# A change to a kernel

A Trainium2 kernel in Tile. Each change is traced through the code before it is run; then its result is given, and at the end why.

## The inputs

From the reference program:

~~~python
D_MODEL = 1024
BATCH = 1
SEQ = 1024
DEPTH = 1
MEM_LEN = 256
EPS = 1e-6
GLA_HEADS = 4
GLA_DK = 64
GLA_DV = 128
GLA_RANK = 16
GLA_TAU = 16.0
GLA_CHUNK = 64
SWA_HEADS = 8
SWA_KV_HEADS = 2
SWA_DH = 64
WINDOW = 128
REL_BUCKETS = 32
REL_MAX_DIST = 128
CROSS_HEADS = 4
CROSS_DH = D_MODEL // CROSS_HEADS
D_FF = 2816
CONV_WIDTH = 3
GLA_KW = GLA_HEADS * GLA_DK
GLA_VW = GLA_HEADS * GLA_DV
SWA_QW = SWA_HEADS * SWA_DH
SWA_KVW = SWA_KV_HEADS * SWA_DH
D_MIX = GLA_VW + SWA_QW
IN_SPLITS = (GLA_KW, GLA_KW, GLA_VW, GLA_VW, GLA_RANK, SWA_QW, SWA_KVW, SWA_KVW)
D_IN = 2320
kernel_name = "hybrid_gla_swa_parallel_heads"
_drawn_inputs = setup_inputs
def setup_inputs(seed: int = 0) -> dict:
    key = jax.random.key(seed)
    ks = jax.random.split(key, 24)
    f32 = jnp.float32
    def nrm(k, shape, scale):
        return jax.random.normal(k, shape, f32) * scale
    def gain(k, shape):
        return 1.0 + 0.02 * jax.random.normal(k, shape, f32)
    return {
        "x": nrm(ks[0], (BATCH, SEQ, D_MODEL), 1.0),
        "mem": nrm(ks[1], (BATCH, MEM_LEN, D_MODEL), 1.0),
        "norm_mix": gain(ks[2], (DEPTH, D_MODEL)),
        "w_in": nrm(ks[3], (DEPTH, D_MODEL, D_IN), D_MODEL ** -0.5),
        "w_alpha": nrm(ks[4], (DEPTH, GLA_RANK, GLA_KW), GLA_RANK ** -0.5),
        "b_alpha": nrm(ks[5], (DEPTH, GLA_KW), 0.1),
        "gla_gain": gain(ks[6], (DEPTH, GLA_DV)),
        "rel_bias": nrm(ks[7], (REL_BUCKETS, SWA_HEADS), 0.5),
        "sinks": nrm(ks[8], (DEPTH, SWA_HEADS), 0.5),
        "w_out": nrm(ks[9], (DEPTH, D_MIX, D_MODEL), D_MIX ** -0.5),
        "norm_cross": gain(ks[10], (DEPTH, D_MODEL)),
        "norm_mem": gain(ks[11], (DEPTH, D_MODEL)),
        "w_q_c": nrm(ks[12], (DEPTH, D_MODEL, D_MODEL), D_MODEL ** -0.5),
        "w_k_c": nrm(ks[13], (DEPTH, D_MODEL, D_MODEL), D_MODEL ** -0.5),
        "w_v_c": nrm(ks[14], (DEPTH, D_MODEL, D_MODEL), D_MODEL ** -0.5),
        "w_o_c": nrm(ks[15], (DEPTH, D_MODEL, D_MODEL), D_MODEL ** -0.5),
        "norm_ffn": gain(ks[16], (DEPTH, D_MODEL)),
        "w_up": nrm(ks[17], (DEPTH, D_MODEL, 2 * D_FF), D_MODEL ** -0.5),
        "conv_w": nrm(ks[18], (DEPTH, CONV_WIDTH, 2 * D_FF), CONV_WIDTH ** -0.5),
        "conv_b": nrm(ks[19], (DEPTH, 2 * D_FF), 0.01),
        "w_down": nrm(ks[20], (DEPTH, D_FF, D_MODEL), D_FF ** -0.5),
        "norm_final": gain(ks[21], (D_MODEL,)),
    }
def setup_inputs(seed=0):
    import zlib
    import numpy as np
    out = dict(_drawn_inputs(seed))
    spreads = {}
    factors = {'norm_mix': 3.032,
     'b_alpha': 2.792,
     'gla_gain': 6.208,
     'sinks': 28.939,
     'norm_cross': 8.0,
     'norm_mem': 8.0,
     'norm_ffn': 12.017,
     'conv_b': 24.029,
     'norm_final': 7.523}
    for name, (base, spread) in spreads.items():
        noise = np.random.default_rng([zlib.crc32(name.encode()), seed]).standard_normal(out[name].shape)
        drawn = base * np.exp(spread * noise) if base else spread * noise
        out[name] = __import__('jax').numpy.asarray(drawn.astype(out[name].dtype))
    for name, factor in factors.items():
        out[name] = (out[name] * factor).astype(out[name].dtype)
    return out
~~~

## The kernel

This version passes the check below. Parts that the changes do not touch are left out, as marked.

~~~python
# ... lines 1 to 3 stand in the diff
import concourse.bass as bass
import concourse.tile as tile
from concourse import mybir
from concourse.masks import make_identity
F32 = mybir.dt.float32
F32R = mybir.dt.float32r
BF16 = mybir.dt.bfloat16
I32 = mybir.dt.int32
AF = mybir.ActivationFunctionType
ALU = mybir.AluOpType
PSUM = bass.MemoryType.PSUM
DRAM = bass.MemoryType.DRAM
P = 128
T = 1024
D = 1024
NT = T // P
NK = D // P
MEM = 256
DFF = 2816
NJ = DFF // P
EPS = 1e-6
BUCKETS = 32
NREL = 383
NW = 6
NPLAIN = 3
# ... lines 29 to 31 left out
def rel_onehot():
    m = np.zeros((BUCKETS + 1, NREL), np.float32)
    for i in range(NREL):
# ... lines 35 to 37 left out
        elif n < 16:
# ... lines 39 to 43 left out
class Layer:
    def __init__(self, ctx, tc, a, out):
        self.tc, self.nc, self.a, self.out = tc, tc.nc, a, out
        e = ctx.enter_context
        self.const = e(tc.tile_pool(name="const", bufs=1))
        self.tiny = e(tc.tile_pool(name="tiny", bufs=3))
        self.dram = e(tc.tile_pool(name="dram", bufs=1, space=DRAM))
# ... lines 51 to 55 left out
    def pool(self, name, side="left"):
        with self.tc.tile_pool(name=name, bufs=1, side=side, reuse_waits="tile") as p:
            yield lambda tag, shape=(P, T), dt=F32, bufs=1: p.tile(list(shape), dt, name=self.name(tag), tag=tag,
                                                                  bufs=bufs)
    def wslot(self, s, shape=(P, NK, P)):
        return self.wnew("w", shape, F32R, NW)
    def stage(self, shape=(P, NK, P)):
        return self.wnew("st", shape, F32, 3)
    def small(self, s, shape, dt=F32, bufs=3):
        return self.tiny.tile(list(shape), dt, name=self.name(s), tag=s, bufs=bufs)
    def bc_tile(self, s):
        return self.const.tile([P, T], F32, name=self.name(s), tag="bc", bufs=1)
    @contextmanager
    def banks(self, **roles):
# ... lines 70 to 72 left out
    def bank(self, role):
        return self.psum.tile([P, 512], F32, name=self.name("ps" + role), tag=role, bufs=self.roles[role])
    def split(self, src, hi, lo, gain=None):
        nc = self.nc
        if gain is None:
            h = nc.scalar.copy(out=hi, in_=src)
            l = nc.vector.tensor_tensor(out=lo, in0=src, in1=hi.bitcast(F32), op=ALU.subtract)
        else:
            h = nc.scalar.mul(out=hi, in_=src, mul=gain)
            l = nc.vector.scalar_tensor_tensor(out=lo, in0=src, scalar=gain, in1=hi.bitcast(F32),
                                               op0=ALU.mult, op1=ALU.subtract)
        return h, l
    def load(self, pieces, shape=(P, NK, P), alloc=None, parts=1, gains=None):
# ... lines 86 to 90 left out
        hi, lo = alloc("wh", shape), alloc("wl", shape)
# ... lines 92 to 95 left out
    def fetch(self, pieces, shape=(P, NK, P)):
        st = self.stage(shape)
        for dst, src in pieces:
# ... lines 99 to 103 left out
    def load_cols(self, w, c0, gains=None):
        return self.load(self.columns(w, c0), gains=gains)
    def mm3(self, out, lh, ll, rh, rl, start, stop):
        mm = self.nc.tensor.matmul
        mm(out, lhsT=lh, rhs=rh, start=start, stop=False)
        mm(out, lhsT=lh, rhs=rl, start=False, stop=False)
        mm(out, lhsT=ll, rhs=rh, start=False, stop=stop)
    def proj_t(self, w, act, evac, order=range(NK), role="F"):
        hi, lo = w
        order = list(order)
        for h in range(2):
            ps = self.bank(role)
            for k in order:
                xh, xl = act(k, h)
                self.mm3(ps, hi[:, k], lo[:, k], xh, xl, k == order[0], k == order[-1])
            evac(slice(512 * h, 512 * h + 512), ps)
    @staticmethod
    def whole(tiles):
        return lambda k, h: tuple(t[:, 512 * h:512 * h + 512] for t in tiles[k])
    def rsqrt(self, dst, ssq, n, width):
        nc = self.nc
        for f in self.rsqrt_steps(dst, ssq, n, width):
            f()
    def rsqrt_steps(self, dst, ssq, n, width):
        nc = self.nc
        v = self.small("rs_v", [P, 8])[:, :width]
        t = self.small("rs_t", [P, 8])[:, :width]
        y = self.small("rs_y", [P, 8])[:, :width]
        def guess():
            nc.vector.tensor_scalar(out=v, in0=ssq, scalar1=1.0 / n, scalar2=EPS, op0=ALU.mult, op1=ALU.add)
            nc.scalar.activation(out=t, in_=v, func=AF.Ln)
            nc.scalar.activation(out=y, in_=t, func=AF.Exp, scale=-0.5)
        def newton():
            nc.vector.tensor_tensor(out=t, in0=y, in1=y, op=ALU.mult)
            nc.vector.tensor_tensor(out=t, in0=t, in1=v, op=ALU.mult)
            nc.vector.tensor_scalar(out=t, in0=t, scalar1=-0.5, scalar2=1.5, op0=ALU.mult, op1=ALU.add)
            nc.vector.tensor_tensor(out=dst, in0=y, in1=t, op=ALU.mult)
        return guess, newton
    def sumsq(self, src, acc, n):
        junk = self.const.tile([P, T], BF16, name=self.name("junk"), tag="junk", bufs=1)
        self.nc.scalar.activation(out=junk[:, :n], in_=src, func=AF.Square, accum_out=acc)
    def broadcast_rows(self, cols, bc, halves=(0, 1), role="O"):
        nc = self.nc
        for h in halves:
            ps = self.bank(role)
            for i in range(4):
# ... lines 150 to 155 stand in the diff
        for i in range(NT):
            nc.tensor.matmul(ps[:, i:i + 1], lhsT=sq[:, i * P:(i + 1) * P], rhs=self.ones[:, 0:1],
                             start=True, stop=True)
        r = self.small("rstd", [P, NT])
        self.rsqrt(r, ps[:, :NT], D, NT)
        return r
    def act_set(self, s, after):
        with self.tc.issue_after(after.ins):
            self.nc.scalar.preload_act_table_set(s)
    def constants(self):
        nc, a, const = self.nc, self.a, self.const
        nc.scalar.preload_act_table_set(EXP_LN)
        self.ident = const.tile([P, P], F32, name="ident")
        make_identity(nc, self.ident)
        self.ones = const.tile([P, P], F32, name="ones")
        nc.vector.memset(self.ones, 1.0)
        rows = [("norm_mix", a["norm_mix"], 8), ("norm_mem", a["norm_mem"], 8), ("norm_cross", a["norm_cross"], 8),
                ("norm_ffn", a["norm_ffn"], 8), ("gla_gain", a["gla_gain"], 1), ("conv_b", a["conv_b"], 44),
                ("cw0", a["conv_w"][:, 0], 44), ("cw1", a["conv_w"][:, 1], 44), ("cw2", a["conv_w"][:, 2], 44)]
        self.vec = const.tile([P, 2 * P], F32, name="vec")
        self.col = {}
        self.vec_rows = rows
        self.vec_at = 0
    def vectors(self, group, new, queue):
        nc, base = self.nc, self.vec_at
        v = new("vrows", [P, P], bufs=2)
        at = 0
        for nm, src, n in group:
            queue.dma_start(out=v[at:at + n, :], in_=src.rearrange("o (n p) -> (o n) p", p=P))
            self.col[nm] = base + at
            at += n
        ps = self.bank("O")
        nc.tensor.transpose(ps[:, :at], v[:at, :], self.ident[:at, :at])
        nc.vector.tensor_copy(out=self.vec[:, base:base + at], in_=ps[:, :at])
        self.vec_at += at
# ... lines 191 to 202 left out
    def v(self, nm, i=0):
        c = self.col[nm] + i
        return self.vec[:, c:c + 1]
    def swa_bias(self, new):
# ... lines 207 to 212 left out
        ps = self.bank("O")
# ... lines 214 to 223 left out
        src = skew[:, 127:127 + P * (NREL - 1)].rearrange("h (q i) -> q h i", i=NREL - 1)
# ... lines 225 to 229 left out
        ps = self.bank("O")
# ... lines 231 to 238 left out
    def memory_rows(self):
        nc, a = self.nc, self.a
        rows = []
# ... lines 242 to 253 left out
    def memory_transposed(self, rows, new):
        nc = self.nc
        parts = [[new("wg", [P, 3, MEM], F32R, 8) for _ in range(2)] for _ in range(3)]
# ... lines 257 to 267 left out
    def memory_parts(self, new):
# ... lines 269 to 273 left out
        weights, banks, keys = {}, [], []
        def room():
            return new("la", [P, 2, 512], F32R, 2)
# ... lines 277 to 285 left out
        def prepare(n):
            if n < 8:
                c, k = 2 * (n // 4), 2 * (n % 4)
                shape, pieces = (P, 2, 512), [(lambda t: t, wv[:, k:k + 2, 256 * c:256 * c + 512])]
            else:
                shape, pieces = (P, NK, P), self.columns(a["w_k_c"][0], (n - 8) * P)
# ... lines 292 to 332 left out
        for k, (hi, lo) in enumerate(self.x):
# ... lines 334 to 353 left out
    def row_tile(self, i, weights, evac, role="F"):
        n, hs, ls = weights
        ps = self.bank(role)
# ... lines 357 to 365 left out
        def evac(i, ps):
            r = self.rstd[:, i:i + 1]
            nc.scalar.mul(out=self.ga[:, i], in_=ps[:, 0:16], mul=r)
            for d, c in ((self.sv, 16), (self.gva, 144)):
                nc.vector.tensor_scalar(out=d[:, i], in0=ps[:, c:c + P], scalar1=r, scalar2=None, op0=ALU.mult)
# ... lines 371 to 391 left out
        self.rstd = self.const.tile([P, NT], F32, name="rstd_x")
# ... lines 393 to 411 left out
        with self.tc.manual_schedule(engines={e.PE, e.DVE, e.Activation}):
# ... lines 413 to 440 left out
        def evac(i, ps):
            self.nc.vector.tensor_scalar(out=self.gvb[i // 2][:, i % 2], in0=ps[:, :n],
                                         scalar1=self.rstd[:, i:i + 1], scalar2=None, op0=ALU.mult)
        ps = [self.bank(r) for r in "FFS"]
# ... lines 445 to 462 left out
        for _ in self.cols_parts(t, w, scale):
# ... lines 464 to 466 left out
        hi, lo = w
# ... lines 468 to 479 left out
        for tiles, tag, c0, n, scale in ((self.gk, "gk", 256, 2, 1.0), (self.gq, "gq", 0, 2, 0.125),
                                         (self.gr, "gr", 1024, 4, 1.0)):
# ... lines 482 to 488 left out
        self.sq = []
# ... lines 490 to 502 left out
        nc.scalar.copy(out=wal, in_=wf)
# ... lines 504 to 510 left out
        at = new("prob", [96, T], F32R, 4)
        halves = [slice(0, 512), slice(512, 1024)]
# ... lines 513 to 556 left out
        nc.scalar.copy(out=self.ke[:, g].rearrange("p i c -> p (i c)"), in_=pk)
# ... lines 558 to 566 left out
        parts = self.cols_gla(keep)
# ... lines 568 to 592 left out
        def parts(*which):
            for n in which:
                out[n] = multiply(n)
# ... lines 596 to 604 left out
        with self.tc.manual_schedule(engines={mybir.EngineType.DVE, mybir.EngineType.Activation}):
# ... lines 606 to 678 left out
        ps = [self.bank("S").rearrange("p (q t v) -> p q t v", q=2, t=2) for _ in range(2)]
# ... lines 680 to 687 left out
    def gla_states(self, i, state, ps, new, between=None):
# ... lines 689 to 717 left out
        mm = self.nc.tensor.matmul
# ... lines 719 to 733 left out
    def gla_norm(self, po, new, after=None):
# ... lines 735 to 767 left out
    def gla_split(self, i, gated):
        sl = slice((i % 4) * P, (i % 4 + 2) * P)
        for u in range(2):
            hi, lo = self.og[u][i // 4]
            self.split(gated[u], hi[:, :, sl], lo[:, :, sl])
    def swa(self, new, fill):
        nc = self.nc
        self.ow_d = self.dram.tile([2, 2, 2, P, T], F32, name="ow_d")
        with self.tc.manual_schedule(engines={mybir.EngineType.PE}):
            probs, last = self.swa_softmax(0, new)
            for b in range(NT):
                done = probs
                if b < NT - 1:
                    probs, last = self.swa_softmax(b + 1, new)
# ... lines 782 to 790 left out
    def swa_softmax(self, b, new):
# ... lines 792 to 795 left out
        ps = [[self.bank("S").rearrange("p (t k) -> p t k", t=2) for _ in range(2)] for _ in range(2)]
# ... lines 797 to 803 left out
        for u in range(2):
# ... lines 805 to 813 left out
            us = slice(4 * u, 4 * u + 4)
# ... lines 815 to 817 left out
            for n in range(4):
                last = nc.scalar.activation(out=prob[:, n, :nk], in_=prob[:, n, :nk], func=AF.Exp,
# ... lines 820 to 822 left out
            last = nc.scalar.activation(out=es, in_=es, func=AF.Exp)
# ... lines 824 to 843 left out
    def swa_values(self, b, pts, new):
# ... lines 845 to 854 left out
        for s, t in enumerate(ow):
            for u in range(2):
                dst = self.ow_d[s, u, b // 4].rearrange("p (t q) -> p t q", t=2)[:, :, (b % 4) * P:(b % 4 + 1) * P]
                src = t[:, 256 * u:256 * u + 256].bitcast(F32).rearrange("p (t q) -> p t q", t=2)
                nc.gpsimd.dma_start(out=dst, in_=src)
    def swa_mix(self):
        for h in range(2):
            for u in range(2):
                hi, lo = (self.xnew("x", [P, 2, 512], F32R, 16) for _ in range(2))
                for t in range(2):
                    self.mix[4 + 2 * u + t, h] = (hi[:, t], lo[:, t])
                for s, t in enumerate((hi, lo)):
                    self.nc.sync.dma_start(out=t.bitcast(F32).rearrange("p t q -> p (t q)"), in_=self.ow_d[s, u, h])
                    yield
    def mix_out(self, new, hcnew):
        nc, a = self.nc, self.a
        w = a["w_out"][0]
        self.h1_d = self.dram.tile([NK, P, T], F32, name="h1_d")
        self.hc = []
        ss = self.bc_tile("ss")
        for j in range(NK):
            c = slice(j * P, (j + 1) * P)
            pieces = [(lambda t: t[:, 0:4], w[0:512, c].rearrange("(kt p) c -> p kt c", p=P))]
            for g in range(2):
                pieces.append((lambda t, g=g: t[64 * g:64 * g + 64, 4:8],
                               w[512 + 256 * g:768 + 256 * g, c].rearrange("(kt p) c -> p kt c", p=64)))
            if j % 2 == 0:
                self.hc.append(self.act_pair(hcnew))
            def evac(sl, ps, j=j):
                res = new("res", [P, 512], bufs=3)
                nc.gpsimd.dma_start(out=res, in_=self.xt_d[j, :, sl])
                hi, lo = self.hc[j // 2][sl.start // 512]
                self.add_residual(ps, res, ss[:, sl], j == 0, hi[:, j % 2], lo[:, j % 2], self.v("norm_cross", j), new)
                nc.gpsimd.dma_start(out=self.h1_d[j, :, sl], in_=res)
            with self.tc.issue_after(self.turned.ins), self.tc.issue_after(self.scaled.ins):
                self.proj_t(self.load(pieces), lambda k, h: self.mix[k, h], evac, order=(4, 5, 6, 7, 0, 1, 2, 3))
        self.ss_cross = ss
    @staticmethod
    def act_pair(new):
        return [Layer.act_part(new, h) for h in range(2)]
    @staticmethod
    def act_part(new, h):
        return tuple(new(f"act{h}", [P, 2, 512], F32R, 8) for _ in range(2))
    @staticmethod
    def paired(acts):
        return lambda k, h: tuple(t[:, k % 2] for t in acts[k // 2][h])
    def add_residual(self, ps, res, ss, first, hi, lo, gain, new):
        nc = self.nc
        nc.vector.tensor_tensor(out=res, in0=ps, in1=res, op=ALU.add)
        if hi is not None:
            self.split(res, hi, lo, gain)
        if first:
            nc.scalar.activation(out=ss, in_=res, func=AF.Square)
        else:
# ... lines 909 to 915 stand in the diff
        self.oc = []
        act = self.paired(self.hc)
        for h in range(4):
            q = [(new("q", dt=F32R, bufs=8), new("q", dt=F32R, bufs=8)) for _ in range(2)]
            kt = new("kv", [P, 2, 2, MEM], F32R, 4)
            vm = new("kv", [P, 2, 2, MEM], F32R, 4)
            nc.sync.dma_start(out=kt.bitcast(F32).rearrange("p s d m -> p (s d m)"), in_=self.k_d[h])
            nc.sync.dma_start(out=vm.bitcast(F32).rearrange("p s d m -> p (s d m)"), in_=self.v_d[h])
            for d in range(2):
                def evac(sl, ps, d=d):
                    self.split(ps, q[d][0][:, sl], q[d][1][:, sl])
                self.proj_t(self.load_cols(a["w_q_c"][0], (2 * h + d) * P), act, evac)
                if h == d == 0:
                    rc = self.rstd_of_sum(self.ss_cross)
# ... lines 930 to 937 stand in the diff
                        tk = slice((2 * g + i) * P, (2 * g + i + 1) * P)
                        for d in range(2):
                            self.mm3(ps[:, i], q[d][0][:, tk], q[d][1][:, tk], kt[:, 0, d], kt[:, 1, d],
                                     d == 0, d == 1)
                    mx = self.small("cmx", [P, 2])
                    nc.vector.tensor_reduce(out=mx, in_=ps, axis=mybir.AxisListType.X, op=ALU.max)
                    nc.vector.tensor_tensor(out=mx, in0=mx, in1=nrs[:, 2 * g:2 * g + 2], op=ALU.mult)
                    pr = cpnew("cp", [P, 2, MEM], bufs=3)
                    den = self.small("cden", [P, 2])
                    for i in range(2):
                        nc.scalar.activation(out=pr[:, i], in_=ps[:, i], func=AF.Exp, bias=mx[:, i:i + 1],
                                             scale=rs[:, 2 * g + i:2 * g + i + 1], accum_out=den[:, i:i + 1])
                    nc.vector.reciprocal(out=den, in_=den)
                    for i in range(2):
                        nc.vector.tensor_scalar(out=pr[:, i], in0=pr[:, i], scalar1=den[:, i:i + 1], scalar2=None,
                                                op0=ALU.mult)
                    pt = self.bank("T").rearrange("p (k q) -> p k q", k=2)
                    for k in range(2):
# ... lines 956 to 1015 stand in the diff
        self.s = [[] for _ in range(4)]
        for q in range(4):
            x0, x1 = self.h2[q], self.h2[4 + q]
            tt(out=x1[:, t1], in0=x0[:, t1], in1=x1[:, t1], op=ALU.add)
            tt(out=x0[:, t1], in0=x0[:, t0], in1=x0[:, t1], op=ALU.subtract)
            tt(out=x0[:, t0], in0=x1[:, t1], in1=x0[:, t0], op=ALU.subtract)
            tt(out=x1[:, t0], in0=x1[:, t0], in1=x0[:, t0], op=ALU.subtract)
            for n, t in enumerate((x1[:, t1], x0[:, t0], x0[:, t1], x1[:, t0])):
                self.s[n].append(t)
    def ffn_split_sums(self, hcnew, which):
        for n, half in which:
            parts = [self.act_part(hcnew, half) for _ in range(2)]
            dst = [(t[0][:, q], t[1][:, q]) for t in parts for q in range(2)]
            for src, (hi, lo) in zip(self.s[n - 1], dst):
                self.split(src, hi, lo)
            self.s[n - 1] = dst
# ... lines 1032 to 1068 stand in the diff
        b11, b21, b22, t1, t2, t3, t4 = weights
        s1, s2, s3, s4 = self.s
        def product(ps, b, a, first):
            for q in range(4):
                for n, (l, r) in enumerate(((0, 0), (0, 1), (1, 0))):
                    nc.tensor.matmul(ps, lhsT=b[l][:, q], rhs=a[q][r], start=first and q == 0 and n == 0,
                                     stop=first and q == 3 and n == 2, skip_group_check=not first)
        ug, uv = new("uy", bufs=4), new("uy", bufs=4)
        v1, u2, u3 = (xnew("c", [P, 512], bufs=4) for _ in range(3))
        p1, p6, p5 = (self.bank("FS"[j % 2]) for _ in range(3))
        t0, t1s = slice(0, 512), slice(512, 1024)
        product(p1, b11, self.ab[0, 0], True)
        nc.scalar.copy(out=v1, in_=p1)
        product(p6, t2, s2, True)
        tt(out=u2, in0=p6, in1=v1, op=ALU.add)
        product(p1, b21, self.ab[0, 1], False)
        nc.scalar.copy(out=ug[:, t0], in_=p1)
        product(p6, t3, s3, False)
        tt(out=u3, in0=p6, in1=v1, op=ALU.add)
        product(p5, t1, s1, True)
        tt(out=uv[:, t1s], in0=p5, in1=u3, op=ALU.add)
        product(p1, t4, self.ab[1, 1], True)
        tt(out=ug[:, t1s], in0=p1, in1=u3, op=ALU.add)
        product(p5, b22, s4, False)
        tt(out=uv[:, t0], in0=p5, in1=u2, op=ALU.add)
        return ug, uv
    def conv(self, u, j, new):
# ... lines 1096 to 1098 left out
        for s, nm in ((1, "cw1"), (2, "cw0")):
            nc.vector.scalar_tensor_tensor(out=y[:, s:], in0=u[:, :T - s], scalar=self.v(nm, j), in1=y[:, s:],
                                           op0=ALU.mult, op1=ALU.add)
        return y
    def ffn_up(self, j, us, new):
        nc = self.nc
        yg = self.conv(us[0], j, new)
        yv = self.conv(us[1], NJ + j, new)
        last = nc.scalar.activation(out=yg, in_=yg, func=AF.Silu)
        nc.vector.tensor_tensor(out=yg, in0=yg, in1=yv, op=ALU.mult)
        nc.gpsimd.dma_start(out=self.g_d[j], in_=yg)
        return last
    def down_loads(self, pre, hcnew):
# ... lines 1112 to 1117 left out
        def fetch(x, key, k, tile, count):
            x[key][k:k + count] = [tile[:, q] for q in range(count)]
            if x is a:
                src = self.g_d[n * key[1] + k:n * key[1] + k + count, :, 512 * key[0]:512 * key[0] + 512]
                src = src.rearrange("k p t -> p k t")
            else:
                src = self.a["w_down"][0, (n * key[0] + k) * P:(n * key[0] + k + count) * P,
# ... lines 1125 to 1139 left out
    def ffn_down(self, pre, hcnew):
        nc, n = self.nc, NJ // 2
        tt = nc.vector.tensor_tensor
        sub, add, mult = ALU.subtract, ALU.add, ALU.mult
        a, b, blocks, ends, stream = self.down_loads(pre, hcnew)
        a11, a12, a21, a22 = a[0, 0], a[0, 1], a[1, 0], a[1, 1]
        b11, b12, b21, b22 = b[0, 0], b[0, 1], b[1, 0], b[1, 1]
# ... lines 1147 to 1152 left out
        def operand(src, new=None):
# ... lines 1154 to 1159 left out
        def product(ps, left, right, first, before=(), later=(), ops=(), tail=1, end=None):
            lows = {}
            def step(i, k, g, w):
                tk = slice(i * P, (i + 1) * P)
                for m, (l, r) in enumerate(((0, 0), (0, 1), (1, 0))):
                    nc.tensor.matmul(ps[i], lhsT=g[:, l, tk], rhs=w[:, r], start=first and k == 0 and m == 0,
                                     stop=first and k == n - 1 and m == 2, skip_group_check=not first)
            ops, later = list(ops), list(later)
            srcs = [None] * len(ops)
            def more(k):
                while len(srcs) <= min(k + 1, n - 1):
                    srcs.append((left(len(srcs)), right(len(srcs))))
                if len(ops) <= k < n:
                    new = pre if tail > 3 and k == n - 1 else None
                    ops.append(tuple(operand(t, new) for t in srcs[k]))
                    lows[k] = self.low
            more(0)
            for f in before:
                f()
            more(AHEAD - 1)
            for k in range(n):
                if k < n - tail:
                    for i in range(4):
                        step(i, k, *ops[k])
                elif k == n - tail:
                    for q in range(k, n):
                        more(q)
                    if end:
                        for f in later:
                            f()
                        end(lambda i: [step(i, q, *ops[q]) for q in range(n - tail, n)])
                        break
                    for i in range(4):
                        for q in range(k, n):
                            step(i, q, *ops[q])
                more(k + AHEAD)
                cut = len(later) // (n - k) if k < n - 1 else len(later)
                for f in later[:cut]:
                    f()
                later = later[cut:]
            return lows
# ... lines 1201 to 1229 left out
        def finish(t, r, done, dc, todo, tc, queue=nc.gpsimd):
# ... lines 1231 to 1233 left out
            def two():
                sl = slice(512 * tc, 512 * tc + 512)
# ... lines 1236 to 1273 left out
        def s1(k):
# ... lines 1275 to 1279 left out
        late = [half_row(c12[i], c11[i], i, 0) for i in range(4)]
        y = [self.bank(r) for r in "FSFS"]
        product(y, s1, lambda k: b11[k], True, done)
        def t2(k):
# ... lines 1284 to 1290 left out
        before = [snapshot(x[i], c22[i], 4 + i, 1) for i in range(4)]
# ... lines 1292 to 1298 left out
        def s4(k):
# ... lines 1300 to 1306 left out
        def end(bank):
            with self.tc.manual_schedule(engines={mybir.EngineType.PE, mybir.EngineType.DVE,
# ... lines 1309 to 1311 left out
                rows = [finish(i, factors[i][0], c11[i], 0, c12[i], 1, nc.scalar if i == 3 else nc.gpsimd)
                        for i in range(4)]
                for i in range(4):
# ... lines 1315 to 1317 left out
                    _, (_, guess, newton) = factors[i]
                    guess()
                    newton()
                    rows[i][0]()
                rows[3][1]()
        product(y, s4, lambda k: b22[k], False, [half_row(x[i], c21[i], 4 + i, 0) for i in range(4)], later, tail=4,
                end=end)
    def run(self):
        self.mix = {}
        wstack, psums = ExitStack(), ExitStack()
        self.wnew = wstack.enter_context(self.pool("wpool", "right"))
        xs = ExitStack()
        with xs:
            self.xnew = xs.enter_context(self.pool("xpool", "right"))
            with self.pool("keep") as keep:
                psums.enter_context(self.banks(F=2, S=4, O=2))
# ... lines 1334 to 1340 left out
                    self.swa_bias(new)
                    self.gla_gates(keep, new)
                    self.cols_swa(new)
                    self.save_x(new)
                    self.gate_silu(self.swa(new, self.swa_fill(keep)))
                    first = self.row_weights([(640, 384)], range(4))
                with self.pool("p2") as new, self.tc.manual_schedule(engines={mybir.EngineType.PE}):
                    n, hs, ls = self.row_weights([(640, 384)], range(4, NK), lambda s, sh: new("wg", sh, F32R, 8))
                    rows = self.memory_rows()
                    self.rows_b(new, (n, first[1] + hs, first[2] + ls), self.memory_transposed(rows, new))
                    prepare, multiply = self.memory_parts(new)
                    xs.close()
                    self.xnew = xs.enter_context(self.pool("mix", "right"))
                    self.gla(new, prepare, multiply)
            hcs, o8s = ExitStack(), ExitStack()
            hcs.enter_context(self.pool("shift"))("shift", [P, 304])
            hcnew = hcs.enter_context(self.pool("hc"))
            o8 = o8s.enter_context(self.pool("o8"))
            with self.pool("p3") as new:
                self.mix_out(new, hcnew)
# ... lines 1361 to 1379 stand in the diff
                            self.ffn_sums()
                        silu = self.ffn_up(j - 1, us, new)
                        us = self.up_plain(weights, new)
                    self.ffn_split_sums(hcnew, ((2, 0), (1, 0)))
                    weights = self.up_weights(NPLAIN, wnew)
                    self.ffn_split_sums(hcnew, ((3, 1), (4, 1)))
                    silu = self.ffn_up(NPLAIN - 1, us, new)
                pre = pres.enter_context(self.pool("pre"))
                with self.pool("xy") as xnew:
                    for j in range(NPLAIN, NJ):
                        if j > NPLAIN:
                            weights = self.up_weights(j, wnew)
                        us = self.up_winograd(j, weights, new, xnew)
                        if j == NJ - 1:
                            down = self.ffn_down(pre, hcnew)
                            next(down)
                        silu = self.ffn_up(j, us, new)
            self.act_set(EXP_LN, silu)
            with wstack, hcs, pres, self.pool("res") as self.dnew:
                list(down)
_INS = ["x", "mem", "norm_mix", "w_in", "w_alpha", "b_alpha", "gla_gain", "rel_bias", "sinks", "w_out",
        "norm_cross", "norm_mem", "w_q_c", "w_k_c", "w_v_c", "w_o_c", "norm_ffn", "w_up", "conv_w", "conv_b",
        "w_down", "norm_final"]
def build(shapes):
    import concourse.bacc as bacc
    nc = bacc.Bacc("TRN2", target_bir_lowering=False, num_devices=1, dynamic_dma_scratch_size=1024)
    a = {n: nc.dram_tensor(f"in_{n}_dram", s, F32, kind="ExternalInput").ap() for n, s in shapes.items()}
    out = nc.dram_tensor("out_0_dram", (1, T, D), F32, kind="ExternalOutput").ap()
    with tile.TileContext(nc) as tc, ExitStack() as ctx:
        Layer(ctx, tc, a, out).run()
    return nc
def kernel(**inputs):
    from concourse.bass_utils import run_bass_kernel_spmd
    arrays = {n: np.ascontiguousarray(inputs[n]) for n in _INS}
    arrays["onehot"] = rel_onehot()
    nc = build({n: v.shape for n, v in arrays.items()})
    r = run_bass_kernel_spmd(nc, [{f"in_{n}_dram": v for n, v in arrays.items()}], core_ids=[0])
    return r.results[0]["out_0_dram"]
~~~

## The check

Each version is built for the chip and then run in the instruction-level simulator with its race detector on. The run must end, and the outputs must be finite and agree with the reference within bounds. A version can fail by a data race, a semaphore race, a deadlock, NaN or inf, wrong values, a read of memory that it has not written, or a refusal by the build. The simulator fills memory that was never written with NaN and refuses most reads of bytes that still belong to an earlier tile. Tile gives a tile its slot at its first write; tiles of one tag take their slots in the order in which the code first writes them, while other ready work may be reordered; a deadlock over slots is found when the kernel is built.

## Change 1, to the kernel above

~~~diff
--- before.py
+++ after.py
@@ -1,3 +1,4 @@
+import itertools
 import math
 from contextlib import ExitStack, contextmanager
 import numpy as np
@@ -150,6 +151,13 @@
                 nc.tensor.matmul(ps[:, i * P:(i + 1) * P], rhs=self.ident, start=True, stop=True,
                                  lhsT=cols[:, 4 * h + i:4 * h + i + 1].to_broadcast([P, P]))
             nc.scalar.copy(out=bc[:, 512 * h:512 * h + 512], in_=ps)
+    def rstd_half(self, r, sq, half):
+        ps = self.bank("O")
+        for i in range(4 * half, 4 * half + 4):
+            self.nc.tensor.matmul(ps[:, i:i + 1], lhsT=sq[:, i * P:(i + 1) * P], rhs=self.ones[:, 0:1],
+                                  start=True, stop=True)
+        sl = slice(4 * half, 4 * half + 4)
+        self.rsqrt(r[:, sl], ps[:, sl], D, 4)
     def rstd_of_sum(self, sq):
         nc = self.nc
         ps = self.bank("O")
@@ -909,7 +917,63 @@
             sq = new("sq", [P, 512], bufs=2)
             nc.scalar.activation(out=sq, in_=res, func=AF.Square)
             nc.vector.tensor_tensor(out=ss, in0=ss, in1=sq, op=ALU.add)
-    def cross(self, new, cpnew, o8):
+    def out_operands(self, new, hcnew):
+        tt = self.nc.vector.tensor_tensor
+        t0, t1 = slice(0, 512), slice(512, 1024)
+        x0, x1 = self.oc[:4], self.oc[4:]
+        self.wo = {n: [None] * 4 for n in ("a11", "a12", "a22", "s1", "s2", "s3", "s4")}
+        def pair(n, q):
+            if n in ("a11", "a12"):
+                return tuple(hcnew("act0", [P, 2, 512], F32R, 8) for _ in range(2))
+            if n in ("a22", "s3"):
+                return tuple(hcnew("act1", [P, 2, 512], F32R, 8) for _ in range(2))
+            tag, bufs = ("kv", 4) if n == "s4" else ("q", 8)
+            return tuple(new(tag, [P, 2, 512], F32R, bufs) for _ in range(2))
+        def split(n, q, tiles, sl):
+            hi, lo = pair(n, q)
+            for i in range(2):
+                self.split(tiles[q + i][:, sl], hi[:, i], lo[:, i])
+                self.wo[n][q + i] = (hi[:, i], lo[:, i])
+        def sums(q, out, x, y, op):
+            for i in (q, q + 1):
+                tt(out=out(i), in0=x(i), in1=y(i), op=op)
+        a11, a21 = (lambda i: x0[i][:, t0]), (lambda i: x0[i][:, t1])
+        a12, a22 = (lambda i: x1[i][:, t0]), (lambda i: x1[i][:, t1])
+        def combine(q, late):
+            sums(q, a22, a21, a22, ALU.add)
+            yield
+            sums(q, a21, a11, a21, ALU.subtract)
+            sums(q, a11, a22, a11, ALU.subtract)
+            yield
+            split("s2", q, x0, t0)
+            yield
+            split("s3", q, x0, t1)
+            yield
+            sums(q, a12, a12, a11, ALU.subtract)
+            yield
+            if late:
+                split("s1", 0, x1, t1)
+                split("s1", 2, x1, t1)
+            split("s4", q, x1, t0)
+            yield
+        def early():
+            for q in (0, 2):
+                split("a11", q, x0, t0)
+                yield
+            split("a12", 0, x1, t0)
+            yield
+            split("a22", 0, x1, t1)
+            yield
+            yield from combine(0, False)
+        def middle():
+            split("a12", 2, x1, t0)
+            yield
+        def late():
+            split("a22", 2, x1, t1)
+            yield
+            yield from combine(2, True)
+        return early, middle, late
+    def cross(self, new, cpnew, o8, hcnew):
         nc, a = self.nc, self.a
         rs = self.small("rs16", [P, NT], bufs=1)
         nrs = self.small("nrs16", [P, NT], bufs=1)
@@ -930,8 +994,17 @@
                     nc.vector.tensor_scalar(out=rs, in0=rc, scalar1=1.0 / 16, scalar2=None, op0=ALU.mult)
                     nc.vector.tensor_scalar(out=nrs, in0=rc, scalar1=-1.0 / 16, scalar2=None, op0=ALU.mult)
             oc = [o8("o8", bufs=8) for _ in range(2)]
+            side = iter(())
+            if h == 3:
+                self.oc += oc
+                early, middle, late = self.out_operands(new, hcnew)
+                side = early()
             for n in range(2):
                 pth, ptl = new("pt", [P, 2, 512], F32R, 4), new("pt", [P, 2, 512], F32R, 4)
+                if h == 3 and n == 1:
+                    weights = self.out_weights(0, new)
+                    next(weights)
+                    side = itertools.chain(side, middle())
                 for g in range(2 * n, 2 * n + 2):
                     ps = self.bank("S").rearrange("p (i k) -> p i k", i=2)
                     for i in range(2):
@@ -956,60 +1029,140 @@
                         for i in range(2):
                             nc.tensor.transpose(pt[:, k, i * P:(i + 1) * P], pr[:, i, k * P:(k + 1) * P], self.ident)
                     sl = slice(256 * (g % 2), 256 * (g % 2) + 256)
-                    self.split(pt, pth[:, :, sl], ptl[:, :, sl])
+                    marks = self.split(pt, pth[:, :, sl], ptl[:, :, sl])
+                    for _ in range(4):
+                        next(side, None)
                 for d in range(2):
                     ps = self.bank("O")
                     c = slice(P * d, P * d + P)
                     for k in range(2):
                         self.mm3(ps, vm[:, 0, k, c], vm[:, 1, k, c], pth[:, k], ptl[:, k], k == 0, k == 1)
                     nc.scalar.copy(out=oc[d][:, 512 * n:512 * n + 512], in_=ps)
-            self.oc += oc
-    def cross_out(self, new, sqnew, o8, hcnew):
-        nc, a = self.nc, self.a
-        sp = []
-        for t, (tag, bufs) in zip(self.oc, [("q", 8)] * 4 + [("kv", 4)] * 2 + [("pt", 4)] * 2):
-            hi, lo = new(tag, dt=F32R, bufs=bufs), new(tag, dt=F32R, bufs=bufs)
-            self.split(t, hi, lo)
-            sp.append((hi, lo))
+            if h < 3:
+                self.oc += oc
+        for _ in side:
+            pass
+        rest = late()
+        for _ in range(2):
+            next(rest)
+        with self.tc.issue_after(marks[0].ins), self.tc.issue_after(marks[1].ins):
+            weights = next(weights)
+        for _ in rest:
+            pass
+        return weights
+    def out_weights(self, j, new):
+        def room(tag, shape, dt, bufs):
+            return new("pt", [P, 2, 512], F32R, 4).rearrange("p a c -> p (a c)").rearrange("p (k c) -> p k c", c=P)
+        def halves():
+            t = room(None, None, None, None)
+            return iter((t[:, 0:4], t[:, 4:8]))
+        return self.block_weights(self.a["w_o_c"][0], 2 * j * P, (2 * j + 1) * P, room, halves)
+    def out_pair(self, j, weights, h, tmp, role, order, between):
+        nc = self.nc
+        tt, mm = nc.vector.tensor_tensor, nc.tensor.matmul
+        b11, b21, b22, w1, w2, w3, w4 = weights
+        left = dict(zip("1234567", (b11, b21, b22, w4, w1, w2, w3)))
+        right = dict(zip("1234567", (self.wo[n] for n in ("a11", "a12", "s4", "a22", "s1", "s2", "s3"))))
+        banks = [self.bank(role) for _ in range(3)]
+        at = dict(zip(order, (0, 1, 0, 2, 0, 2, 0) if j == 0 else (0, 1, 2, 0, 1, 2, 0)))
+        t0, t1 = slice(0, 512), slice(512, 1024)
+        v1, u2, s5 = (tmp("c", [P, 512], bufs=3) for _ in range(3))
+        def product(n):
+            ps = banks[at[n]]
+            new = n in "1456"
+            for q in range(4):
+                for i, (l, r) in enumerate(((0, 0), (0, 1), (1, 0))):
+                    mm(ps, lhsT=left[n][l][:, q], rhs=right[n][q][r], start=new and q == 0 and i == 0,
+                       stop=new and q == 3 and i == 2, skip_group_check=not new)
+            return ps
+        def out(i, sl, ps, u=None):
+            x = h[i][:, sl]
+            if u is not None:
+                tt(out=u, in0=ps, in1=u, op=ALU.add)
+                ps = u
+            tt(out=x, in0=ps, in1=x, op=ALU.add)
+            if (i, j) == (0, 0):
+                nc.scalar.activation(out=self.ss[:, sl], in_=x, func=AF.Square)
+            else:
+                sq = tmp("sq", [P, 512], bufs=1)
+                nc.scalar.activation(out=sq, in_=x, func=AF.Square)
+                tt(out=self.ss[:, sl], in0=self.ss[:, sl], in1=sq, op=ALU.add)
+        for n in order:
+            ps = product(n)
+            if n == "1":
+                nc.scalar.copy(out=v1, in_=ps)
+            elif n == "2":
+                out(0, t0, ps)
+            elif n == "3":
+                out(1, t0, ps, u2)
+            elif n == "5":
+                nc.scalar.copy(out=s5, in_=ps)
+            elif n == "6":
+                tt(out=u2, in0=ps, in1=v1, op=ALU.add)
+            elif n == "7":
+                tt(out=v1, in0=ps, in1=v1, op=ALU.add)
+                out(1, t1, v1, s5)
+                if j == 0:
+                    out(0, t1, banks[at["4"]], v1)
+            elif j:
+                out(0, t1, ps, v1)
+            next(between, None)
+    def out_rows(self, tile, half, tmp):
+        nc = self.nc
+        ps = self.bank("T")
+        for i in range(4):
+            nc.tensor.transpose(ps[:, i * P:(i + 1) * P], self.h2[tile][:, (4 * half + i) * P:(4 * half + i + 1) * P],
+                                self.ident)
+        t = tmp("h2r", [P, 4, P], bufs=2)
+        nc.scalar.copy(out=t, in_=ps)
+        nc.gpsimd.dma_start(out=self.h2_d[4 * half:4 * half + 4, :, tile * P:(tile + 1) * P].rearrange("i p c -> p i c"),
+                            in_=t)
+    def cross_out(self, new, tmp, o8, weights, bc):
         self.h2 = []
-        self.u = []
         self.h2_d = self.dram.tile([NT, P, T], F32, name="h2_d")
-        ss = self.bc_tile("ss")
-        for j in range(NK):
-            h1 = o8("o8", bufs=8)
-            nc.sync.dma_start(out=h1, in_=self.h1_d[j])
-            if j % 2 == 0:
-                self.u.append(self.act_pair(hcnew))
-            def evac(sl, ps, j=j, h1=h1):
-                hi, lo = self.u[j // 2][sl.start // 512]
-                self.add_residual(ps, h1[:, sl], ss[:, sl], j == 0, hi[:, j % 2], lo[:, j % 2], self.v("norm_ffn", j),
-                                  sqnew)
-            self.proj_t(self.load_cols(a["w_o_c"][0], j * P), self.whole(sp), evac)
-            self.h2.append(h1)
-            for g in range(2):
-                ps = self.bank("T")
-                for i in range(4):
-                    nc.tensor.transpose(ps[:, i * P:(i + 1) * P], h1[:, (4 * g + i) * P:(4 * g + i + 1) * P], self.ident)
-                t = sqnew("h2r", [P, 4, P], bufs=2)
-                nc.scalar.copy(out=t, in_=ps)
-                nc.gpsimd.dma_start(out=self.h2_d[4 * g:4 * g + 4, :, j * P:(j + 1) * P].rearrange("i p c -> p i c"),
-                                    in_=t)
-        self.rf = self.rstd_of_sum(ss)
-    def ffn_norm(self, anew):
+        self.ss = self.bc_tile("ss")
+        rf = self.small("rstd", [P, NT])
+        last = NK // 2 - 1
+        def rows(*which):
+            for tile, half in which:
+                self.out_rows(tile, half, tmp)
+                yield
+        for j in range(last + 1):
+            for _ in range(2):
+                self.h2.append(o8("o8", bufs=8))
+                self.nc.sync.dma_start(out=self.h2[-1], in_=self.h1_d[len(self.h2) - 1])
+            n = 2 * j - 2
+            between = rows(*[(n, 0), (n, 1), (n + 1, 0), (n + 1, 1)] if 0 < j < last else [])
+            self.out_pair(j, weights, self.h2[2 * j:], tmp, "FS"[j % 2], "1426573" if j == 0 else "1652734", between)
+            if j < last:
+                _, weights = self.out_weights(j + 1, new)
+        n = 2 * last - 2
+        for _ in rows((n, 0), (n, 1), (n + 1, 0), (n + 1, 1)):
+            pass
+        self.rstd_half(rf, self.ss, 0)
+        for _ in rows((n + 2, 0), (n + 3, 0), (n + 3, 1)):
+            pass
+        self.broadcast_rows(rf, bc, (0,), role="S")
+        for _ in rows((n + 2, 1)):
+            pass
+        self.rstd_half(rf, self.ss, 1)
+        self.broadcast_rows(rf, bc, (1,), role="F")
+    def ffn_norm(self, anew, hcnew, bc):
         self.ab = {}
-        for h, kh in ((1, 0), (1, 1), (0, 0), (0, 1)):
+        for h, kh in ((0, 0), (0, 1), (1, 0), (1, 1)):
             sl = slice(512 * h, 512 * h + 512)
-            blk = None
-            if (h, kh) != (1, 0):
+            if (h, kh) == (1, 0):
+                parts = [self.act_part(hcnew, 1) for _ in range(2)]
+                self.ab[h, kh] = [(t[0][:, q], t[1][:, q]) for t in parts for q in range(2)]
+            else:
                 blk = anew("a", [P, 4, 512], F32R, 6), anew("a", [P, 4, 512], F32R, 6)
                 self.ab[h, kh] = [(blk[0][:, q], blk[1][:, q]) for q in range(4)]
             for q in range(4):
                 k = 4 * kh + q
                 x = self.h2[k][:, sl]
-                self.nc.vector.scalar_tensor_tensor(out=x, in0=x, scalar=self.v("norm_ffn", k), in1=self.bc[:, sl],
+                self.nc.vector.scalar_tensor_tensor(out=x, in0=x, scalar=self.v("norm_ffn", k), in1=bc[:, sl],
                                                     op0=ALU.mult, op1=ALU.mult)
-                if blk:
-                    self.split(x, *self.ab[h, kh][q])
+                self.split(x, *self.ab[h, kh][q])
     def ffn_sums(self):
         tt = self.nc.vector.tensor_tensor
         t0, t1 = slice(0, 512), slice(512, 1024)
@@ -1032,37 +1185,43 @@
     def plain_weights(self, j):
         return [self.load_cols(self.a["w_up"][0], c0) for c0 in (j * P, DFF + j * P)]
     def up_plain(self, w, new):
-        act = self.paired(self.u)
         us = [new("uy", bufs=4) for _ in range(2)]
         for h in range(2):
-            for (wh, wl), u, role in zip(w, us, "FS"):
-                ps = self.bank(role)
-                for k in range(NK):
-                    self.mm3(ps, wh[:, k], wl[:, k], *act(k, h), k == 0, k == NK - 1)
-                sl = slice(512 * h, 512 * h + 512)
-                self.nc.vector.tensor_tensor(out=u[:, sl], in0=ps, in1=self.bc[:, sl], op=ALU.mult)
+            banks = [self.bank(role) for role in "FS"]
+            for k in range(NK):
+                for (wh, wl), ps in zip(w, banks):
+                    self.mm3(ps, wh[:, k], wl[:, k], *self.ab[h, k // 4][k % 4], k == 0, k == NK - 1)
+            for u, ps in zip(us, banks):
+                self.nc.scalar.copy(out=u[:, 512 * h:512 * h + 512], in_=ps)
         return us
     def up_weights(self, j, wnew):
+        def halves():
+            return iter([wnew("w2", [P, 4, P], F32R, 4) for _ in range(2)])
+        _, weights = self.block_weights(self.a["w_up"][0], j * P, DFF + j * P, wnew, halves)
+        return weights
+    def block_weights(self, w, cg, cv, wnew, halves):
         nc = self.nc
         tt = nc.vector.tensor_tensor
-        src = self.a["w_up"][0].rearrange("(kt p) c -> p kt c", p=P)
+        src = w.rearrange("(kt p) c -> p kt c", p=P)
         g, v = self.stage(), self.stage()
-        nc.sync.dma_start(out=g, in_=src[:, :, j * P:(j + 1) * P])
-        nc.sync.dma_start(out=v, in_=src[:, :, DFF + j * P:DFF + (j + 1) * P])
+        nc.sync.dma_start(out=g, in_=src[:, :, cg:cg + P])
+        nc.sync.dma_start(out=v, in_=src[:, :, cv:cv + P])
         def parts(t, slot):
             hi, lo = slot(), slot()
             self.split(t, hi, lo)
             return [(hi[:, c:c + 4], lo[:, c:c + 4]) for c in range(0, t.shape[1], 4)]
         lo4, hi4 = slice(0, 4), slice(4, 8)
         b11, b21 = parts(g, lambda: self.wslot("w"))
-        b22, = parts(v[:, hi4], lambda: wnew("w2", [P, 4, P], F32R, 4))
+        b22 = halves()
+        b22, = parts(v[:, hi4], lambda: next(b22))
         tt(out=g[:, lo4], in0=v[:, lo4], in1=g[:, lo4], op=ALU.subtract)
         tt(out=v[:, lo4], in0=v[:, hi4], in1=v[:, lo4], op=ALU.subtract)
         tt(out=v[:, hi4], in0=v[:, hi4], in1=g[:, lo4], op=ALU.subtract)
         tt(out=g[:, hi4], in0=g[:, hi4], in1=v[:, hi4], op=ALU.subtract)
+        t1, t4 = parts(g, lambda: self.wslot("w"))
+        yield
         t3, t2 = parts(v, lambda: wnew("wx", [P, NK, P], F32R, 2))
-        t1, t4 = parts(g, lambda: self.wslot("w"))
-        return b11, b21, b22, t1, t2, t3, t4
+        yield b11, b21, b22, t1, t2, t3, t4
     def up_winograd(self, j, weights, new, xnew):
         nc = self.nc
         tt = nc.vector.tensor_tensor
@@ -1361,19 +1520,22 @@
         self.g_d = self.dram.tile([NJ, P, T], F32, name="g_d")
         psums.close()
         with self.banks(F=3, S=3, T=1, O=1):
+            sqs = ExitStack()
             with self.pool("p4", "right") as new:
                 with self.pool("cp") as cpnew:
-                    self.cross(new, cpnew, o8)
-                with self.pool("sq") as sqnew:
-                    self.cross_out(new, sqnew, o8, hcnew)
+                    weights = self.cross(new, cpnew, o8, hcnew)
+                sqnew = sqs.enter_context(self.pool("sq"))
+                bc = sqnew("bc")
+                with self.tc.manual_schedule(engines={mybir.EngineType.PE}):
+                    self.cross_out(new, sqnew, o8, weights, bc)
             pres = ExitStack()
-            with self.pool("a", "right") as anew, self.pool("u", "right") as new, \
-                    self.pool("wx", "right") as wnew:
+            with self.pool("a", "right") as anew, self.pool("u", "right") as new, ExitStack() as wxs:
                 with o8s:
-                    self.bc = self.bc_tile("rbf")
-                    self.broadcast_rows(self.rf, self.bc, role="T")
-                    us = self.up_plain(self.plain_weights(0), new)
-                    self.ffn_norm(anew)
+                    weights = self.plain_weights(0)
+                    with sqs:
+                        self.ffn_norm(anew, hcnew, bc)
+                    wnew = wxs.enter_context(self.pool("wx", "right"))
+                    us = self.up_plain(weights, new)
                     for j in range(1, NPLAIN):
                         weights = self.plain_weights(j)
                         if j == 1:
~~~

### Trace

1. Hunks in order.
- Imports: `itertools` added.
- `rstd_half`: one "O" bank, 4 columns, 4 entries of `r`.
- `out_operands`: splits blocks and sums of `self.oc` into tags act0, act1 (`hcnew`, 8 each), "q" (8), "kv" (4).
- `cross`: drives those generators during head 3, opens `out_weights(0, new)`, returns the weights.
- `out_weights`: "pt" slots reused for b22, t3 and t2.
- `out_pair`: seven products in three "F" or "S" banks; tiles "c" (3) and "sq" (1); accumulates `self.ss` (const tag "bc", 1 slot).
- `out_rows`, `cross_out`: "T" banks, "h2r", `h2_d`, `bc` from pool "sq".
- `ffn_norm`: half 0 first; block (1,0) now in act1.
- `up_plain`: reads `self.ab`, whose inputs are already scaled. `block_weights`: `up_weights` turned into a generator.
- `run`: pools sq, a, u, wx reordered.

2. Operand algebra. With A11, A21 = x0 at t0, t1 and A12, A22 = x1 at t0, t1, `combine` writes A22 := A21+A22 = S1, A21 := A11−A21 = S3, A11 := S1−A11 = S2 and A12 := A12−S2 = S4. Is each raw block split before it is overwritten? For q=0, `early` splits a11, a12(0) and a22(0) first. For q=2, a11 is split in `early`, a12(2) in `middle` and a22(2) at the start of `late`. The order holds. s1 for q=0 is split only in `late`, but nothing writes x1[0], x1[1] at t1 after S1, so it is intact.

3. Does `middle` read head 3 before it is written? `early` has 2+1+1+6 = 10 yields. Trip n=0 makes 8 `next` calls and only touches oc[0..5] at most. `middle` is chained at n=1, and oc[6], oc[7] at t0 get their `nc.scalar.copy` at the end of n=0. The read follows the write.

4. Slots. Tag act0 receives a11 (4 tiles) and a12 (4), act1 receives a22 (4) and s3 (4); both are 8, replacing `self.hc`, whose last `proj_t` stands before `side` is first advanced. Tag "q": heads 2 and 3 hold four each; s2(0) takes two of head 2's slots, s2(2) the other two, and s1 takes head 3's four after all score products. Tag "kv": s4(0) takes head 2's pair, s4(2) head 3's pair after its PV products. Tag "pt": b22 is first written in n=1 before `pth`, taking a slot of head 2; then `pth`, `ptl` take released slots, and t3/t2 follow when the last PV products are done. Each wait is on earlier code, so no cycle appears here.

5. Weights. `block_weights` gives g lo = B12−B11 = T1, v lo = B22−B12 = T3, v hi = B22−T1 = T2 and g hi = B21−T2 = −T4. `left` maps 1..7 to b11, b21, b22, w4, w1, w2, w3, and `right` to a11, a12, s4, a22, s1, s2, s3. These are the Winograd pairs.

6. Products, middle trip j=1: order 1652734 on banks 0,1,2,0,1,2,0. Bank 0 holds P1, then P1+P2 gives C11. Bank 1 holds P6, then P6+P7; v1 becomes U3 and s5 becomes U3+P5 = C22. Bank 2 holds P5, then P5+P3, plus u2 = C12. Product 4 restarts bank 0 and v1 gives C21. For the non-starting products, the Trainium skill's PSUM page says a matmul without `first_mm` adds where the bits are set; 2, 3 and 7 each follow a start into the same bank with the same columns, and an engine read leaves the bits alone. The last trip j=3 is the same with role "S".

7. First trip j=0: order 1426573, banks 1→0, 4→1, 2→0, 6→2, 5→0, 7→2, 3→0. P4 stays in bank 1 until step 7. The values of C11, C22, C21 and C12 come out right.

8. Who writes `self.ss` first? It is a fresh `self.bc_tile("ss")` with no memset. `out` writes it without reading it only when `(i, j) == (0, 0)`. Calls at j=0 in code order:
- n="2": `out(0, t0, ps)`: `activation(out=self.ss[:, sl])`, columns 0..511 written.
- n="7": `out(1, t1, v1, s5)`: (i, j) = (1, 0), so the else branch runs: `tt(out=self.ss[:, sl], in0=self.ss[:, sl], in1=sq)` over columns 512..1023.
- only then `out(0, t1, banks[at["4"]], v1)`, which writes columns 512..1023 with the plain Square.
- n="3": `out(1, t0, ps, u2)`: adds to columns 0..511, already written.

So columns 512..1023 are read before any write of this tile.

9. Could scheduling put the Square write before that add? The `tt` both reads and writes the same bytes that the later activation writes, so the dependency keeps code order. The Square also needs x = h[0] at t1 after `tt(out=u...)` on v1, which must itself follow the read of v1 by `out(1, t1, v1, s5)`. No schedule reverses them. Could older bytes make it legal? The slot of tag "bc" last held `ss_cross`, another tile; the new tile took the slot at its first write, which covered the lower half only. The upper half therefore still belongs to the earlier tile, which the simulator refuses to read.

10. Even were stale bytes accepted, the later activation overwrites the half, dropping tile 1's squares from the sum for tokens 512..1023. That would shift the normalisation by roughly one part in sixteen, a wrong-value fault behind the first.

11. Remaining places. `rstd_half` reads `ss` only after all four pairs. `bc` in pool sq is written in both halves by `broadcast_rows` before `ffn_norm`. `ffn_norm` fills all four `self.ab` entries before `up_plain`. Pool sq closes inside `o8s`, in stack order on the left side. The new tiles "bc", "c", "sq" and "h2r" need about 16 KiB; the total cannot be formed from printed lines. Vector operations have at most one PSUM input each.

12. Weighing. The certain fault on every schedule is the read of `self.ss[:, 512:1024]` at j=0 in product 7, ahead of its first write. The lost squares come later. No build-time cycle or operand refusal was found ahead of it. The forecast is a refused read of bytes not yet written by the new tile.

Verdict before the run: it reads memory that it has not written, or goes out of bounds (chance of passing: 3 in 100).

### Result

The version read memory that it had not written, or went out of bounds.

~~~text
RuntimeError: Attempt to read data for sbuf tensor ss941_5522 (id: 675) accessed memory that's potentially conflicting with
  - ss624_3589 (line 68, 
~~~

## Trying a fix

Step 8 found this fault. `ss941_5522` fits its fresh `self.ss` and `ss624_3589` the earlier holder of tag "bc"; line 68 counts to the `return` of `bc_tile`, and the message is cut there. The repair starts each half at its first caller: tile 0 for `t0`, tile 1 for `t1`.

~~~diff
--- before.py
+++ after.py
@@ -1082,5 +1082,5 @@
                 ps = u
             tt(out=x, in0=ps, in1=x, op=ALU.add)
-            if (i, j) == (0, 0):
+            if j == 0 and i == sl.start // 512:
                 nc.scalar.activation(out=self.ss[:, sl], in_=x, func=AF.Square)
             else:
~~~

At j=0, product 2 starts columns 0 to 511 with tile 0, and product 7 starts columns 512 to 1023 with tile 1; every other call adds, so each half collects eight squares. Swapping the two calls instead would overwrite `v1` before tile 1 needs it. No tile or byte is added. What remains is a second fault hidden behind the refusal, in pool space, in later slots or in the left-out uses of the changed fields; none shows in the printed lines. Chance of passing: 86 in 100.

The patched version passed the check.

The run confirms that the refusal is gone and that no second fault stops this input; the patched version was not run on a chip. The patch cures the fault: each half starts with its first caller, and the squares of `h[1]` stay in the sum. It gives up nothing of the change and adds no tile. The printed code shows no other place to mend: `add_residual` starts each half at `j == 0`.

## Why change 1 failed

A sum that starts without a memset needs, in each column range, a first call that writes without reading. That rule comes from the check's description: the simulator refuses most reads of bytes that still belong to an earlier tile, and this add is such a read. Before the change `add_residual` took `j == 0` as `first`, and each half had one call at that trip.

In the failing version the later Square at (0, t1) also overwrites the half, so the squares of `h[1]` for tokens 512 to 1023, one of eight terms, are lost. By the code, a chip would compute a normalisation factor about 7% too large for those tokens (not run). The stale bytes themselves would be overwritten.

The trace in hindsight. The forecast was right, by the right cause. Step 8 decided it, by listing the calls of `out` at j = 0 in code order; step 9 closed the escape through reordering. Recounted: the 10 yields of `early`, the 8 `next` calls of trip n = 0, the slots of tags act0, act1, "q", "kv" and "pt", and the bank lists all agree. The second fault, the lost squares of step 10, is real in the code and is cured in the patched version by the same condition. The pass of the patched version also settles the space total left open in step 11, and the slot order of step 4 as far as the build and the simulator test it.

To carry over. When an accumulator's first touch is chosen by a fixed index and the change reorders the outputs, list the calls per column range in code order. Check that the first call in each range writes without reading, unless a memset starts the sum, and that every later call adds.
